# A change to a kernel

A Trainium2 kernel in raw Bass. Each change is traced through the code before it is run; then its result is given, and at the end why.

## The inputs

From the reference program:

~~~python
D_MODEL = 2048
BATCH = 1
SEQ = 256
DEPTH = 1
HEAD_DIM = 128
RET_HEADS = (D_MODEL // 2) // HEAD_DIM
ATT_Q_HEADS = (D_MODEL // 2) // HEAD_DIM
ATT_KV_HEADS = ATT_Q_HEADS // 4
RET_WIDTH = RET_HEADS * HEAD_DIM
ATT_WIDTH = ATT_Q_HEADS * HEAD_DIM
KV_WIDTH = ATT_KV_HEADS * HEAD_DIM
MIX_WIDTH = RET_WIDTH + ATT_WIDTH
IN_WIDTH = 4 * RET_WIDTH + ATT_WIDTH + 2 * KV_WIDTH
D_FF = 256 * ((8 * D_MODEL // 3 + 255) // 256)
CHUNK = 128
WINDOW = 128
ROPE_THETA = 500000.0
ROPE_DIM = HEAD_DIM // 4
RET_THETA = 10000.0
EPS = 1e-6
kernel_name = "hybrid_retention_swa_sink_macaron"
_drawn_inputs = setup_inputs
def setup_inputs(seed: int = 0) -> dict:
    key = jax.random.key(seed)
    ks = jax.random.split(key, 16)
    f32 = jnp.float32
    nrm = lambda k, shape, scale: jax.random.normal(k, shape, f32) * scale
    gain = lambda k, shape: 1.0 + 0.02 * jax.random.normal(k, shape, f32)
    return {
        "x": jax.random.normal(ks[0], (BATCH, SEQ, D_MODEL), f32),
        "ffn1_norm": gain(ks[1], (DEPTH, D_MODEL)),
        "ffn1_w_gate": nrm(ks[2], (DEPTH, D_MODEL, D_FF), D_MODEL ** -0.5),
        "ffn1_w_up": nrm(ks[3], (DEPTH, D_MODEL, D_FF), D_MODEL ** -0.5),
        "ffn1_w_down": nrm(ks[4], (DEPTH, D_FF, D_MODEL), D_FF ** -0.5),
        "mix_norm": gain(ks[5], (DEPTH, D_MODEL)),
        "w_in": nrm(ks[6], (DEPTH, D_MODEL, IN_WIDTH), D_MODEL ** -0.5),
        "q_norm": gain(ks[7], (DEPTH, HEAD_DIM)),
        "k_norm": gain(ks[8], (DEPTH, HEAD_DIM)),
        "attn_sinks": nrm(ks[9], (DEPTH, ATT_Q_HEADS), 1.0),
        "w_out": nrm(ks[10], (DEPTH, MIX_WIDTH, D_MODEL), MIX_WIDTH ** -0.5),
        "ffn2_norm": gain(ks[11], (DEPTH, D_MODEL)),
        "ffn2_w_gate": nrm(ks[12], (DEPTH, D_MODEL, D_FF), D_MODEL ** -0.5),
        "ffn2_w_up": nrm(ks[13], (DEPTH, D_MODEL, D_FF), D_MODEL ** -0.5),
        "ffn2_w_down": nrm(ks[14], (DEPTH, D_FF, D_MODEL), D_FF ** -0.5),
    }
def setup_inputs(seed=0):
    import zlib
    import numpy as np
    out = dict(_drawn_inputs(seed))
    spreads = {}
    factors = {'ffn1_norm': 5.308,
     'mix_norm': 3.346,
     'q_norm': 8.0,
     'k_norm': 8.0,
     'attn_sinks': 95.372,
     'ffn2_norm': 7.962}
    for name, (base, spread) in spreads.items():
        noise = np.random.default_rng([zlib.crc32(name.encode()), seed]).standard_normal(out[name].shape)
        drawn = base * np.exp(spread * noise) if base else spread * noise
        out[name] = __import__('jax').numpy.asarray(drawn.astype(out[name].dtype))
    for name, factor in factors.items():
        out[name] = (out[name] * factor).astype(out[name].dtype)
    return out
~~~

## The kernel

This version passes the check below. Parts that the changes do not touch are left out, as marked.

~~~python
from contextlib import ExitStack
import concourse.bass as bass
from concourse import mybir
F32 = mybir.dt.float32
F32R = mybir.dt.float32r
ACT = mybir.ActivationFunctionType
ALU = mybir.AluOpType
AX_X = mybir.AxisListType.X
P = 128
EPS = 1e-6
NEG = -1e30
D_MODEL = 2048
SEQ = 256
D_FF = 5632
HD = 128
ROPE = 32
NTOK = SEQ // P
UW = 512
KT = UW // P
KG = D_MODEL // UW
NG = D_MODEL // UW
CH = D_FF // UW
HEADS = UW // HD
RAW = 4
SPLIT = 3
LEAD = SPLIT - 1
MIX = [("in", "kv", 5120), ("in", "qa0", 4096), ("in", "qa1", 4608),
# ... lines 28 to 30 left out
CHUNK_OF = {name: s for s, (_, name, _) in enumerate(MIX)}
OUTS = [name for kind, name, _ in MIX if kind == "out"]
FFN_UNITS = CH * (2 * KG + NG)
MIX_UNITS = 4 * len(MIX)
FIRST = {"ffn1": 0, "mix": FFN_UNITS, "ffn2": FFN_UNITS + MIX_UNITS}
# ... lines 36 to 40 left out
STATS = ["ka", "qa0", "qa1", "y r0", "y r1"]
Z_VECTOR = ["kv", "qa0", "qa1", "qr0", "kr0", "qr1", "kr1"]
Z_SCALAR = ["vr0", "gr0", "vr1", "gr1"]
AFTER = {3: ["ka"], 5: ["T ka"], 7: ["qa0"], 9: ["T qa0"], 10: ["S1 a0"], 11: ["S0 a0"],
         13: ["PT1 a0", "qa1"], 14: ["PT0 a0"], 15: ["PV a0", "qr0"], 16: ["T qa1"], 17: ["S1 a1"],
         18: ["S0 a1"], 19: ["T qr0", "kr0"], 20: ["PT1 a1"], 21: ["PT0 a1"], 22: ["PV a1"],
# ... lines 47 to 53 stand in the diff
        def sb(name, shape, dt=F32):
            return ctx.enter_context(nc.sbuf_tensor(name, shape, dt))
        def sem(name):
            return ctx.enter_context(nc.semaphore(name))
        raw = sb("raw", [P, RAW, KT, UW])
        w_hi = sb("w_hi", [P, SPLIT, KT, UW], F32R)
        w_lo = sb("w_lo", [P, SPLIT, KT, UW], F32R)
        xs = sb("xs", [P, NTOK, D_MODEL])
        hT_hi = sb("hT_hi", [P, KG, KT * SEQ], F32R)
        hT_lo = sb("hT_lo", [P, KG, KT * SEQ], F32R)
        aT_hi = sb("aT_hi", [P, 2, KT * SEQ], F32R)
        aT_lo = sb("aT_lo", [P, 2, KT * SEQ], F32R)
        gate_s = sb("gate_s", [P, NTOK * UW])
        act_s = sb("act_s", [P, NTOK * UW])
        table = sb("table", [P, D_MODEL])
        rows = sb("rows", [P, 2, NTOK * UW])
        square = sb("square", [P, NTOK * UW])
# ... lines 71 to 77 left out
        va = sb("va", [P, NTOK, 2 * HD])
        vr = sb("vr", [P, NTOK, UW])
        const = sb("const", [P, C_ALL])
        qgain = sb("qgain", [P, HD])
        kgain = sb("kgain", [P, HD])
        sink = sb("sink", [P, 2 * HEADS])
        ssq = sb("ssq", [P, NTOK, NG])
        nst = sb("nst", [P, 4 * NTOK])
        hst = sb("hst", [P, 4, 2 * HEADS])
        sst = sb("sst", [P, 8, HEADS])
# ... lines 88 to 94 stand in the diff
        lo_done = sem("lo_done")
        unit_done = sem("unit_done")
# ... lines 97 to 103 stand in the diff
        silu_done = sem("silu_done")
        act_ready = sem("act_ready")
        aT_raw = sem("aT_raw")
        aT_hi_done = sem("aT_hi_done")
        aT_lo_done = sem("aT_lo_done")
        mT_hi_done = sem("mT_hi_done")
        half_done = sem("half_done")
        sum_room = sem("sum_room")
        z_free_v = sem("z_free_v")
        z_free_s = sem("z_free_s")
        work_ready = sem("work_ready")
        work_free = sem("work_free")
        rows_ready = sem("rows_ready")
        head_sq = sem("head_sq")
        head_mean = sem("head_mean")
        head_root = sem("head_root")
        score_max = sem("score_max")
        exp_done = sem("exp_done")
        v_copied = sem("v_copied")
# ... lines 123 to 130 stand in the diff
        decays = table[:, :].rearrange("p (h n) -> p h n", n=SEQ)
        pair = [banks[:, 0:2, :], banks[:, 2:4, :]]
# ... lines 133 to 138 stand in the diff
            return w.rearrange("o (g k p) (c n) -> (o g) c p k n", k=KT, p=P, n=UW)
        def by_rows(w):
            return w.rearrange("o (c k p) (g n) -> (o c) g p k n", k=KT, p=P, n=UW)
        def base(phase):
            return 0 if phase == "ffn1" else CH
        def sums_before(phase):
            return {"ffn1": 0, "mix": 2 * NG * CH, "ffn2": 2 * NG * (CH + len(OUTS))}[phase]
        def up_to(names, name):
            return names.index(name) + 1
# ... lines 148 to 157 stand in the diff
                sp.dma_start(raw[:, slot, :, :], src).then_inc(raw_landed[slot], 16)
            def load_ffn(phase):
                gate, up, down = ffn[phase]
                gate, up, down = by_columns(gate), by_columns(up), by_rows(down)
# ... lines 162 to 175 stand in the diff
                        load(None, g % RAW, gate[g, c], first + g)
                    for g in range(KG):
                        load(None, g % RAW, up[g, c], first + KG + g)
                    for g in range(NG):
                        load(None, g % RAW, down[c - 1, g], first + 2 * KG + g)
                for g in range(NG):
                    u = u0 + FFN_UNITS - NG + g
                    load(u, u % RAW, down[CH - 1, g])
            load_ffn("ffn1")
            win, wout = by_columns(w_in), by_rows(w_out)
            for s, (kind, name, at) in enumerate(MIX):
                for g in range(4):
# ... lines 188 to 203 stand in the diff
                left_hi, left_lo = left
                for k in range(KT):
                    cols = slice((k * NTOK + t) * P, (k * NTOK + t + 1) * P)
                    for n, (a, b) in enumerate(((left_hi, w_hi), (left_hi, w_lo), (left_lo, w_hi))):
                        last = pe.matmul(to, a[:, cols], b[:, slot, k, :],
# ... lines 209 to 211 left out
            def columns(u, slot, g, to):
                pe.wait_ge(lo_done, u + 1)
                left = hT_hi[:, g, :], hT_lo[:, g, :]
                for t in range(NTOK):
                    last = product(slot, left, t, to[:, t, :], g == 0, g == KG - 1)
                last.then_inc(unit_done, 1)
            def transpose(to, of, n):
                for i in range(n):
                    last = pe.transpose(to(i), of(i), ident)
                return last
            def rows_sum(u, slot, which, first_sum, to):
                pe.wait_ge(lo_done, u + 1)
                left = aT_hi[:, which, :], aT_lo[:, which, :]
                pe.wait_ge(sum_room, first_sum + 1)
                product(slot, left, 0, to[0], True, True).then_inc(half_done, 1)
# ... lines 227 to 247 stand in the diff
                of = lambda i: act_s[:, ((i % 2) * KT + i // 2) * P:((i % 2) * KT + i // 2 + 1) * P]
                transpose(at, of, KT * NTOK).then_inc(aT_raw, 1)
# ... lines 250 to 257 stand in the diff
                    u = u0 + 2 * KG + (c - 1) * 12
                    done = base(phase) + c
                    pe.wait_ge(silu_done, done)
                    for g in range(KG):
                        columns(u + g, (2 * KG + g) % SPLIT, g, pair[0])
                        if g == 1:
                            activation_transposes(phase, c - 1)
                    pe.wait_ge(aT_lo_done, done)
                    for g in range(KG):
                        columns(u + KG + g, (3 * KG + g) % SPLIT, g, pair[1])
                    for g in range(NG):
                        s = sums_before(phase) + 2 * NG * (c - 1) + 2 * g
                        rows_sum(u + 2 * KG + g, (4 * KG + g) % SPLIT, 0, s,
                                 [sums[:, (2 * g) % 4, :], sums[:, (2 * g + 1) % 4, :]])
                activation_transposes(phase, CH - 1)
                pe.wait_ge(aT_lo_done, base(phase) + CH)
                for g in range(NG):
# ... lines 275 to 280 stand in the diff
            def head_transposes(name, of_buffer, n):
                use("T " + name)
                pe.wait_ge(rows_ready, up_to(ROWS, name))
                at = lambda i: work[:, i * P:(i + 1) * P]
                of = lambda i: rows[:, of_buffer, ((i % 2) * n + i // 2) * P:((i % 2) * n + i // 2 + 1) * P]
                transpose(at, of, n * NTOK).then_inc(work_ready, 1)
            def scores1(a):
                use(f"S1 a{a}")
                for h in range(HEADS):
                    last = pe.matmul(work[:, h * SEQ:(h + 1) * SEQ], qT[:, h, P:SEQ], kaT[:, a, :],
                                     start=True, stop=True)
                last.then_inc(work_ready, 1)
            def scores0(a):
                use(f"S0 a{a}")
                for h in range(HEADS):
                    last = pe.matmul(work[:, h * P:(h + 1) * P], qT[:, h, 0:P], kaT[:, a, 0:P],
                                     start=True, stop=True)
                last.then_inc(work_ready, 1)
            def attend(a):
                use(f"PV a{a}")
                pe.wait_ge(v_copied, 1)
                cols = slice(a * HD, (a + 1) * HD)
                for h in range(HEADS):
# ... lines 304 to 306 left out
                    last = pe.matmul(work[:, h * SEQ + P:(h + 1) * SEQ], va[:, 1, cols], t1[:, 2 * h + 1, :],
                                     start=False, stop=True)
                last.then_inc(work_ready, 1)
            def retain1(r):
                use(f"R1 r{r}")
                for h in range(HEADS):
                    last = pe.matmul(work[:, h * SEQ:(h + 1) * SEQ], krT[:, h, 0:P], qT[:, h, :],
                                     start=True, stop=True)
                last.then_inc(work_ready, 1)
            def retain0(r):
                use(f"R0 r{r}")
                for h in range(HEADS):
                    last = pe.matmul(work[:, h * P:(h + 1) * P], krT[:, h, P:SEQ], qT[:, h, P:SEQ],
                                     start=True, stop=True)
                last.then_inc(work_ready, 1)
            def retention_rows(r):
                use(f"Y r{r}")
                pe.wait_ge(z_free_s, up_to(Z_SCALAR, f"vr{r}"))
                for h in range(HEADS):
                    cols = slice(h * HD, (h + 1) * HD)
# ... lines 327 to 329 left out
                    last = pe.matmul(y1, t0[:, h, :], vr[:, 1, cols], start=False, stop=True)
                last.then_inc(work_ready, 1)
# ... lines 332 to 364 left out
            def pair_free(s):
# ... lines 366 to 368 left out
                if kind == "out":
                    pe.wait_ge(sum_room, 4 + sums_before("mix") + 2 * NG * OUTS.index(name) + 6)
                elif name in Z_VECTOR:
                    pe.wait_ge(z_free_v, up_to(Z_VECTOR, name))
                else:
                    pe.wait_ge(z_free_s, up_to(Z_SCALAR, name))
            def multiply_mixer():
                u0 = FIRST["mix"]
                pe.wait_ge(silu_done, CH)
# ... lines 378 to 401 stand in the diff
            multiply_mixer()
            multiply_ffn("ffn2", 2)
        @block.scalar
        def _(act):
            def split_hi(u, slot, raw_slot, loads):
                act.wait_ge(raw_landed[raw_slot], 16 * loads)
                act.wait_ge(unit_done, u - SPLIT + 1)
                act.activation(w_hi[:, slot, :, :], raw[:, raw_slot, :, :], ACT.Copy).then_inc(hi_done, 1)
            def split(u):
                if u < UNITS:
                    if u < SPLIT:
                        act.wait_ge(raw_landed[u % RAW], 16)
                        act.activation(w_hi[:, u, :, :], raw[:, u, :, :], ACT.Copy).then_inc(hi_done, 1)
# ... lines 415 to 450 stand in the diff
                    for j in range(12):
                        i = 2 * KG + j + LEAD
                        split_hi(u + j + LEAD, i % SPLIT, i % RAW, (c - 1) * (12 // RAW) + (u0 + i) // RAW + 1)
                        if j == 1:
                            split_activation(phase, c - 1)
                        if j == KG - 1:
                            silu(phase, c, u + j)
                split_activation(phase, CH - 1)
# ... lines 459 to 465 stand in the diff
                act.wait_ge(work_ready, up_to(WORK, name))
            def root(name, n=NTOK * HEADS):
                act.wait_ge(head_mean, up_to(STATS, name))
                act.activation(hst[:, 2, 0:n], hst[:, 1, 0:n], ACT.Sqrt).then_inc(head_root, 1)
# ... lines 470 to 475 left out
            def copy_work(name, to, n):
                wait_work(name)
                act.activation(to, work[:, 0:n], ACT.Copy).then_inc(work_free, 1)
            def side(what):
                kind, _, name = what.partition(" ")
# ... lines 481 to 493 stand in the diff
                    copy_work(what, to[:, :, :].rearrange("p h n -> p (h n)"), 2 * SEQ if name == "ka" else HEADS * SEQ)
                elif kind == "S1":
                    exps(2 * int(name[1]) + 1, int(name[1]), s1, SEQ)
                elif kind == "S0":
                    exps(2 * int(name[1]) + 2, int(name[1]), s0, P)
                elif kind == "PT1":
                    copy_work(what, t1[:, :, :].rearrange("p h n -> p (h n)"), 2 * HEADS * P)
                elif kind == "PT0":
                    copy_work(what, t0[:, :, :].rearrange("p h n -> p (h n)"), HEADS * P)
                elif kind in ("PV", "TY"):
                    wait_work(what)
                    act.activation(aT_hi[:, int(name[1]), :], work, ACT.Copy).then_inc(mT_hi_done, 1)
                elif what in ("vr0", "vr1"):
# ... lines 507 to 513 stand in the diff
                    root("y " + name)
                elif what in ("gr0", "gr1"):
                    z_done(what)
                    if what == "gr0":
# ... lines 518 to 539 stand in the diff
            links = [0]
            def mark(ins):
                links[0] += 1
                ins.then_inc(chain, 1)
            def settle():
                dve.wait_ge(chain, links[0])
            def split_lo(u, slot, raw_slot):
                dve.wait_ge(hi_done, u + 1)
                dve.tensor_tensor(w_lo[:, slot, :, :], raw[:, raw_slot, :, :], w_hi[:, slot, :, :].bitcast(F32),
                                  ALU.subtract).then_inc(lo_done, 1)
# ... lines 550 to 581 stand in the diff
                        dve.wait_ge(half_done, (sums_before(phase) + s) // 2 + 1)
                    else:
                        dve.wait_ge(unit_done, u + 1)
                    part = xs[:, t, g * UW:(g + 1) * UW]
                    dve.scalar_tensor_tensor(out=part, in0=to[t], scalar=scale, in1=part, op0=ALU.mult,
                                             op1=ALU.add).then_inc(sum_room, 1)
            def split_activation(phase, c, which=0):
                dve.wait_ge(aT_hi_done, base(phase) + c + 1)
                dve.tensor_tensor(aT_lo[:, which, :], flat(pair[1]), aT_hi[:, which, :].bitcast(F32),
                                  ALU.subtract).then_inc(aT_lo_done, 1)
# ... lines 592 to 602 stand in the diff
                    u = u0 + 2 * KG + (c - 1) * 12
                    for j in range(12):
                        i = 2 * KG + j + LEAD
                        split_lo(u + j + LEAD, i % SPLIT, i % RAW)
# ... lines 607 to 610 left out
                        if j >= 2 * KG:
                            g = j - 2 * KG
                            dve.wait_ge(half_done, sums_before(phase) // 2 + NG * (c - 1) + g + 1)
                            for t in range(NTOK):
                                if t == 1:
                                    dve.wait_ge(unit_done, u + j + 1)
                                part = xs[:, t, g * UW:(g + 1) * UW]
                                dve.scalar_tensor_tensor(out=part, in0=sums[:, (2 * g + t) % 4, :], scalar=0.5,
                                                         in1=part, op0=ALU.mult, op1=ALU.add).then_inc(sum_room, 1)
                split_activation(phase, CH - 1)
                for g in range(NG):
                    u = u0 + FFN_UNITS - NG + g
# ... lines 623 to 628 stand in the diff
                if ROWS.index(name):
                    dve.wait_ge(rows_ready, ROWS.index(name))
            def head_stats(name, n):
                dve.wait_ge(head_sq, up_to(STATS, name))
                mark(dve.tensor_reduce(hst[:, 0, 0:n], square[:, 0:n * HD].rearrange("p (h d) -> p h d", d=HD),
# ... lines 634 to 640 left out
            def each(a, n, d):
                return a.unsqueeze(2).to_broadcast([P, n, d])
            def norm_heads(name, heads, gain, buf, last_use):
                n = NTOK * heads
                z = pair[CHUNK_OF["kv" if name == "ka" else name] % 2][:, :, 0:heads * HD]
                out_rows = rows[:, buf, 0:n * HD]
                if last_use:
# ... lines 648 to 656 stand in the diff
                mark(dve.tensor_tensor(rf, rf, gain[:, :].unsqueeze(1).to_broadcast([P, n, HD]), ALU.mult))
                settle()
                half = ROPE // 2
                turned = act_s[:, 0:n * ROPE].rearrange("p (t h d) -> p t h d", t=NTOK, h=heads)
                over = lambda a, w: a.unsqueeze(2).to_broadcast([P, NTOK, heads, w])
                mark(dve.tensor_tensor(turned[:, :, :, 0:half], r4[:, :, :, half:ROPE],
# ... lines 663 to 668 left out
                dve.tensor_tensor(r4[:, :, :, 0:ROPE], r4[:, :, :, 0:ROPE], turned, ALU.add).then_inc(rows_ready, 1)
            def rotate_heads(name, buf, last_use):
                z = pair[CHUNK_OF[name] % 2].rearrange("p t (h d) -> p t h d", d=HD)
                dve.wait_ge(unit_done, FIRST["mix"] + 4 * CHUNK_OF[name] + 4)
# ... lines 673 to 682 left out
                dve.tensor_tensor(turned[:, :, :, half:HD], z[:, :, :, 0:half],
                                  over(sin_r[:, :, half:HD], half), ALU.mult).then_inc(z_free_v, 1)
# ... lines 685 to 687 left out
            def softmax(what, k, a, s, width, masked):
                wait_work(what)
                own_rows(what.replace("S", "P"))
                dve.scalar_tensor_tensor(out=s[:, :, :], in0=work[:, 0:HEADS * width].rearrange("p (h n) -> p h n", n=width),
                                         scalar=float(HD) ** -0.5,
                                         in1=masked.unsqueeze(1).to_broadcast([P, HEADS, width]),
                                         op0=ALU.mult, op1=ALU.add).then_inc(work_free, 1)
# ... lines 695 to 701 left out
                dve.tensor_tensor(sst[:, 3, :], sinks4, sst[:, 1, :], ALU.subtract).then_inc(score_max, 1)
                dve.wait_ge(exp_done, k)
                mark(dve.tensor_tensor(sst[:, 6, :], sst[:, 4, :], sst[:, 5, :], ALU.add))
                settle()
                mark(dve.reciprocal(sst[:, 7, :], sst[:, 6, :]))
                settle()
                dve.tensor_tensor(s[:, :, :], s[:, :, :], each(sst[:, 7, :], HEADS, width),
# ... lines 709 to 715 stand in the diff
            def side(what):
# ... lines 717 to 722 stand in the diff
                elif what == "qa1":
                    norm_heads("qa1", HEADS, qgain, 0, "T qa0")
                elif what == "qr0":
                    rotate_heads(what, 1, None)
                elif what == "kr0":
# ... lines 728 to 738 left out
                elif kind in ("PV", "TY"):
                    dve.wait_ge(mT_hi_done, up_to(OUTS, name))
                    dve.tensor_tensor(aT_lo[:, int(name[1]), :], work, aT_hi[:, int(name[1]), :].bitcast(F32),
                                      ALU.subtract).then_inc(work_free, 1)
# ... lines 743 to 746 left out
                elif kind == "Y":
# ... lines 748 to 750 left out
                    dve.tensor_tensor(rows[:, buf, :].rearrange("p (h d) -> p h d", d=HD),
                                      work.rearrange("p (h d) -> p h d", d=HD),
                                      each(hst[:, 3, :], NTOK * HEADS, HD), ALU.mult).then_inc(work_free, 1)
                elif what in ("gr0", "gr1"):
                    buf = {"gr0": 1, "gr1": 0}[what]
                    dve.wait_ge(z_free_s, up_to(Z_SCALAR, what))
                    dve.wait_ge(work_free, up_to(WORK, "Y " + what[1:]))
                    dve.tensor_tensor(rows[:, buf, :], rows[:, buf, :], gate_s[:, :], ALU.mult).then_inc(rows_ready, 1)
            def mixer_side():
                for t in range(MIX_UNITS):
                    split(FIRST["mix"] + t + LEAD)
                    s, g = divmod(t, 4)
                    kind, name, _ = MIX[s]
                    if kind == "out":
# ... lines 765 to 779 stand in the diff
    f32 = np.float32
    def rotary(dim, theta):
        inv = f32(theta) ** (-np.arange(0, dim, 2, dtype=f32) / f32(dim))
        ang = np.arange(SEQ, dtype=f32)[:, None] * inv[None, :]
        cos, sin = np.cos(ang), np.sin(ang)
        both = np.concatenate([cos, cos], 1), np.concatenate([-sin, sin], 1)
# ... lines 786 to 792 stand in the diff
    return const, np.ascontiguousarray(decay.transpose(1, 0, 2).reshape(P, -1).astype(f32))
_INS = ["x", "ffn1_norm", "mix_norm", "ffn2_norm", "ffn1_w_gate", "ffn1_w_up", "ffn1_w_down",
        "ffn2_w_gate", "ffn2_w_up", "ffn2_w_down", "w_in", "w_out", "q_norm", "k_norm", "attn_sinks"]
def kernel(**inputs):
    import numpy as np
    import concourse.bacc as bacc
    from concourse.bass_utils import run_bass_kernel_spmd
    const, decay = tables()
# ... lines 801 to 811 left out
~~~

## The check

Each version is built for the chip and then run in the instruction-level simulator with its race detector on. The run must end, and the outputs must be finite and agree with the reference within bounds. A version can fail by a data race, a semaphore race, a deadlock, NaN or inf, wrong values, a read of memory that it has not written, or a refusal by the build. The simulator fills memory that was never written with NaN and refuses most reads of bytes that still belong to an earlier tile.

## Change 1, to the kernel above

~~~diff
--- before.py
+++ after.py
@@ -47,7 +47,7 @@
          23: ["T kr0", "vr0"], 24: ["R1 r0"], 25: ["R0 r0"], 26: ["Y r0"], 31: ["gr0"], 33: ["TY r0"],
          35: ["qr1"], 37: ["T qr1"], 39: ["kr1"], 41: ["T kr1"], 42: ["R1 r1"], 43: ["R0 r1"],
          47: ["vr1"], 48: ["Y r1"], 51: ["gr1"], 53: ["TY r1"]}
-C_ID, C_COS, C_SIN, C_COSA, C_SINA, C_MASK = 0, 128, 384, 640, 704, 768
+C_ID, C_COSA, C_SINA, C_MASK, C_TURN = 0, 128, 192, 256, 512
 C_ALL = 1024
 def build(nc, x, gains, ffn, w_in, w_out, q_norm, k_norm, sinks, consts, decay, out):
     with ExitStack() as ctx:
@@ -88,7 +88,9 @@
         spare = sb("spare", [P, 4])
         banks = ctx.enter_context(nc.psum_tensor("banks", [P, 8, UW], F32))
         x_landed = [sem(f"x_landed{n}") for n in range(NG)]
-        table_landed = sem("table_landed")
+        gain_landed = [sem(f"gain_landed{g}") for g in range(KG)]
+        decay_landed = sem("decay_landed")
+        ident_landed = sem("ident_landed")
         const_landed = sem("const_landed")
         raw_landed = [sem(f"raw_landed{s}") for s in range(RAW)]
         hi_done = sem("hi_done")
@@ -97,7 +99,8 @@
         squared = sem("squared")
         mean_ready = sem("mean_ready")
         root_ready = sem("root_ready")
-        normed = sem("normed")
+        gained = sem("gained")
+        rms_ready = sem("rms_ready")
         hT_raw = sem("hT_raw")
         hT_hi_done = sem("hT_hi_done")
         hT_lo_done = sem("hT_lo_done")
@@ -123,8 +126,9 @@
         chain = sem("chain")
         stored = sem("stored")
         ident = const[:, C_ID:C_ID + P]
-        cos_r = const[:, C_COS:C_COS + NTOK * HD].rearrange("p (t d) -> p t d", t=NTOK)
-        sin_r = const[:, C_SIN:C_SIN + NTOK * HD].rearrange("p (t d) -> p t d", t=NTOK)
+        turn = const[:, C_TURN:C_TURN + NTOK * 2 * HD].rearrange("p (t c d) -> p t c d", t=NTOK, c=2)
+        cos_r, sin_r = turn[:, :, 0, :], turn[:, :, 1, :]
+        rms = nst[:, 6:8]
         cos_a = const[:, C_COSA:C_COSA + NTOK * ROPE].rearrange("p (t d) -> p t d", t=NTOK)
         sin_a = const[:, C_SINA:C_SINA + NTOK * ROPE].rearrange("p (t d) -> p t d", t=NTOK)
         mask = const[:, C_MASK:C_MASK + SEQ]
@@ -133,6 +137,8 @@
         sums = banks[:, 4:8, :]
         work = banks[:, 6:8, :].rearrange("p b n -> p (b n)")
         flat = lambda a: a.rearrange("p b n -> p (b n)")
+        def norm_banks(n, g):
+            return sums[:, 2 * g - 2:2 * g, :] if n == 0 and g in (1, 2) else pair[1]
         x_d = x.rearrange("o (t p) n -> p (o t) n", p=P)
         out_d = out.rearrange("o (t p) n -> p (o t) n", p=P)
         def by_columns(w):
@@ -148,10 +154,16 @@
         block = ctx.enter_context(nc.Block())
         @block.sync
         def _(sp):
-            for n in range(NG):
-                sp.dma_start(xs[:, :, n * UW:(n + 1) * UW], x_d[:, :, n * UW:(n + 1) * UW]).then_inc(x_landed[n], 16)
-            sp.dma_start(table[:, :], gains[0][0].partition_broadcast(P)).then_inc(table_landed, 16)
-            sp.dma_start(const[:, :], consts).then_inc(const_landed, 16)
+            def load_x(g):
+                sp.dma_start(xs[:, :, g * UW:(g + 1) * UW], x_d[:, :, g * UW:(g + 1) * UW]).then_inc(x_landed[g], 16)
+            def load_gain(n, g):
+                cols = slice(g * UW, (g + 1) * UW)
+                sp.dma_start(table[:, cols], gains[n][0, cols].partition_broadcast(P)).then_inc(gain_landed[g], 16)
+            load_x(0)
+            load_gain(0, 0)
+            sp.dma_start(const[:, 0:P], consts[:, 0:P]).then_inc(ident_landed, 16)
+            load_x(1)
+            load_gain(0, 1)
             def load(u, slot, src, at=None):
                 if at is not None or u >= RAW:
                     sp.wait_ge(lo_done, (u if at is None else at) - RAW + 1)
@@ -162,14 +174,19 @@
                 u0 = FIRST[phase]
                 for g in range(KG):
                     load(u0 + g, g % RAW, gate[g, 0])
+                    if phase == "ffn1" and g + 2 < KG:
+                        load_x(g + 2)
+                        load_gain(0, g + 2)
                 for g in range(KG):
                     load(u0 + KG + g, g % RAW, up[g, 0])
                 if phase == "ffn1":
+                    sp.dma_start(const[:, P:C_ALL], consts[:, P:C_ALL]).then_inc(const_landed, 16)
                     sp.dma_start(qgain[:, :], q_norm[0].partition_broadcast(P)).then_inc(const_landed, 16)
                     sp.dma_start(kgain[:, :], k_norm[0].partition_broadcast(P)).then_inc(const_landed, 16)
                     sp.dma_start(sink[:, :], sinks[0].partition_broadcast(P)).then_inc(const_landed, 16)
-                    sp.wait_ge(normed, NTOK * KG)
-                    sp.dma_start(table[:, :], gains[1][0].partition_broadcast(P)).then_inc(table_landed, 16)
+                    sp.wait_ge(gained, KG)
+                    for g in range(KG):
+                        load_gain(1, g)
                 with sp.Fori(1, CH) as c:
                     first = u0 + 2 * KG + (c - 1) * 12
                     for g in range(KG):
@@ -188,16 +205,19 @@
                     u = FIRST["mix"] + 4 * s + g
                     load(u, u % RAW, win[g, at // UW] if kind == "in" else wout[at // UW, g])
                 if name == "qa0":
-                    sp.wait_ge(normed, 2 * NTOK * KG)
-                    sp.dma_start(table[:, :], decay).then_inc(table_landed, 16)
+                    sp.wait_ge(gained, 2 * KG)
+                    sp.dma_start(table[:, :], decay).then_inc(decay_landed, 16)
                 if name == "r0":
                     sp.wait_ge(work_free, up_to(WORK, "R0 r1"))
-                    sp.dma_start(table[:, :], gains[2][0].partition_broadcast(P)).then_inc(table_landed, 16)
+                    for g in range(KG):
+                        load_gain(2, g)
             load_ffn("ffn2")
             for g in range(NG):
-                sp.wait_ge(sum_room, 4 + sums_before("ffn2") + 2 * NG * (CH - 1) + 2 * (g + 1))
-                sp.dma_start(out_d[:, :, g * UW:(g + 1) * UW], xs[:, :, g * UW:(g + 1) * UW]).then_inc(stored, 16)
-            sp.wait_ge(stored, 16 * NG)
+                for t in range(NTOK):
+                    sp.wait_ge(sum_room, 4 + sums_before("ffn2") + 2 * NG * (CH - 1) + 2 * g + t + 1)
+                    cols = slice(g * UW, (g + 1) * UW)
+                    sp.dma_start(out_d[:, t, cols], xs[:, t, cols]).then_inc(stored, 16)
+            sp.wait_ge(stored, 16 * NG * NTOK)
         @block.tensor
         def _(pe):
             def product(slot, left, t, to, start, stop):
@@ -227,21 +247,23 @@
                 pe.wait_ge(sum_room, first_sum + 2)
                 product(slot, left, 1, to[1], True, True).then_inc(unit_done, 1)
             def norm_transposes(n, g):
-                done = n * KG + g
-                pe.wait_ge(normed, NTOK * (done + 1))
-                if done >= 2:
-                    pe.wait_ge(hT_lo_done, done - 1)
-                at = lambda i: sums[:, 2 * (g % 2) + i // 4, (i % 4) * P:(i % 4 + 1) * P]
+                pe.wait_ge(gained, n * KG + g + 1)
+                if n and g or n == 0 and g == 3:
+                    pe.wait_ge(hT_lo_done, n * KG + g if n else 1)
+                at = lambda i: flat(norm_banks(n, g))[:, i * P:(i + 1) * P]
                 of = lambda i: rows[:, g % 2, ((i % 2) * KT + i // 2) * P:((i % 2) * KT + i // 2 + 1) * P]
                 transpose(at, of, KT * NTOK).then_inc(hT_raw, 1)
-            def first_chunk(n, u0, to):
-                norm_transposes(n, 0)
-                norm_transposes(n, 1)
+            def first_chunk(n, u0):
                 for g in range(KG):
+                    if n == 0 and g == 0:
+                        norm_transposes(0, 0)
+                        norm_transposes(0, 1)
                     pe.wait_ge(hT_lo_done, n * KG + g + 1)
-                    columns(u0 + g, (u0 + g) % SPLIT, g, to)
-                    if g + 2 < KG:
-                        norm_transposes(n, g + 2)
+                    columns(u0 + g, (u0 + g) % SPLIT, g, pair[0])
+                    if n == 0 and g + 2 < KG:
+                        norm_transposes(0, g + 2)
+                    if n and g == 0:
+                        norm_transposes(n, KG - 1)
             def activation_transposes(phase, c, which=0):
                 pe.wait_ge(act_ready, base(phase) + c + 1)
                 at = lambda i: flat(pair[1])[:, i * P:(i + 1) * P]
@@ -250,8 +272,8 @@
             def multiply_ffn(phase, n):
                 u0 = FIRST[phase]
                 if phase == "ffn1":
-                    pe.wait_ge(const_landed, 16)
-                first_chunk(n, u0, pair[0])
+                    pe.wait_ge(ident_landed, 16)
+                first_chunk(n, u0)
                 for g in range(KG):
                     columns(u0 + KG + g, (u0 + KG + g) % SPLIT, g, pair[1])
                 with pe.Fori(1, CH) as c:
@@ -275,6 +297,8 @@
                     u = u0 + FFN_UNITS - NG + g
                     s = sums_before(phase) + 2 * NG * (CH - 1) + 2 * g
                     rows_sum(u, u % SPLIT, 0, s, [sums[:, (2 * g) % 4, :], sums[:, (2 * g + 1) % 4, :]])
+                    if phase == "ffn1" and g:
+                        norm_transposes(1, g - 1)
             def use(name):
                 if WORK.index(name):
                     pe.wait_ge(work_free, WORK.index(name))
@@ -378,24 +402,24 @@
                 for s, (kind, name, _) in enumerate(MIX):
                     pair_free(s)
                     if s == 0:
-                        norm_transposes(1, 0)
-                        norm_transposes(1, 1)
+                        first_chunk(1, u0)
                     if kind == "out":
                         pe.wait_ge(work_free, up_to(WORK, {"a": "PV ", "r": "TY "}[name[0]] + name))
                     for g in range(4):
                         t = 4 * s + g
                         u = u0 + t
                         if kind == "in":
-                            if s == 0:
-                                pe.wait_ge(hT_lo_done, KG + g + 1)
-                            columns(u, u % SPLIT, g, pair[s % 2])
-                            if s == 0 and g + 2 < KG:
-                                norm_transposes(1, g + 2)
+                            if s:
+                                columns(u, u % SPLIT, g, pair[s % 2])
                         else:
                             two = pair[s % 2] if g % 2 == 0 else sums[:, 0:2, :]
                             rows_sum(u, u % SPLIT, {"a0": 0, "a1": 1, "r0": 0, "r1": 1}[name],
                                      sums_before("mix") + 2 * NG * OUTS.index(name) + 2 * g,
                                      [two[:, 0, :], two[:, 1, :]])
+                            if name == "r1" and g:
+                                if g == 1:
+                                    pe.wait_ge(sum_room, 4 + sums_before("mix") + 2 * NG * OUTS.index("r0") + 6)
+                                norm_transposes(2, g - 1)
                         for what in AFTER.get(t, ()):
                             side(what)
             multiply_ffn("ffn1", 0)
@@ -415,36 +439,47 @@
                     else:
                         split_hi(u, u % SPLIT, u % RAW, u // RAW + 1)
             def square_x(n, g):
+                if n:
+                    act.wait_ge(sum_room, 4 + sums_before(["", "mix", "ffn2"][n]) - 2 * (NG - 1 - g))
                 for t in range(NTOK):
                     if n or g or t:
                         act.wait_ge(squared, (n * NG + g) * NTOK + t)
                     act.activation(square[:, 0:UW], xs[:, t, g * UW:(g + 1) * UW], ACT.Square,
                                    accum_out=ssq[:, t, g:g + 1]).then_inc(squared, 1)
-            def square_final_x(phase, s):
-                act.wait_ge(sum_room, 4 + sums_before(phase) + s + 2)
-                square_x(1 if phase == "ffn1" else 2, s // 2 % NG)
-            def norm(n, early):
+            def split_norm(n, g):
+                act.wait_ge(hT_raw, n * KG + g + 1)
+                act.activation(hT_hi[:, g, :], flat(norm_banks(n, g)), ACT.Copy).then_inc(hT_hi_done, 1)
+            def root_x(n):
                 act.wait_ge(mean_ready, n + 1)
                 act.activation(nst[:, 4:6], nst[:, 2:4], ACT.Sqrt).then_inc(root_ready, 1)
-                for g in range(KG):
-                    if g < len(early):
-                        split(early[g])
-                    act.wait_ge(hT_raw, n * KG + g + 1)
-                    act.activation(hT_hi[:, g, :], flat(sums[:, 2 * (g % 2):2 * (g % 2) + 2, :]),
-                                   ACT.Copy).then_inc(hT_hi_done, 1)
+            def after_norm_unit(n, g):
+                if g:
+                    split_norm(n, g - 1)
+                square_x(n, g)
+            def after_first_unit(n, g):
+                if n and g == 0:
+                    split_norm(n, KG - 1)
+                    root_x(n)
             def split_activation(phase, c, which=0):
                 act.wait_ge(aT_raw, base(phase) + c + 1)
                 act.activation(aT_hi[:, which, :], flat(pair[1]), ACT.Copy).then_inc(aT_hi_done, 1)
+            def scaled(to, z, func, cols=UW):
+                for t in range(NTOK):
+                    last = act.activation(to[:, t * cols:(t + 1) * cols], z[:, t, :], func, scale=rms[:, t:t + 1])
+                return last
             def silu(phase, c, u):
                 act.wait_ge(unit_done, u + 1)
                 if phase == "ffn2" or not isinstance(c, int):
                     act.wait_ge(act_ready, base(phase) + c)
-                act.activation(gate_s[:, :], flat(pair[0]), ACT.Silu).then_inc(silu_done, 1)
+                scaled(gate_s[:, :], pair[0], ACT.Silu).then_inc(silu_done, 1)
             def ffn_side(phase):
-                u0 = FIRST[phase]
+                u0, n = FIRST[phase], 0 if phase == "ffn1" else 2
                 for i in range(2 * KG):
                     split(u0 + i + LEAD)
+                    if i < KG:
+                        after_first_unit(n, i)
                     if i == KG - 1:
+                        act.wait_ge(rms_ready, n + 1)
                         silu(phase, 0, u0 + i)
                 with act.Fori(1, CH) as c:
                     u = u0 + 2 * KG + (c - 1) * 12
@@ -459,7 +494,7 @@
                 for g in range(NG):
                     split(u0 + FFN_UNITS - NG + g + LEAD)
                     if phase == "ffn1":
-                        square_final_x(phase, 2 * NG * (CH - 1) + 2 * g)
+                        after_norm_unit(1, g)
             def z_done(name):
                 act.wait_ge(unit_done, FIRST["mix"] + 4 * CHUNK_OF[name] + 4)
             def wait_work(name):
@@ -481,13 +516,15 @@
                 if what == "ka":
                     z_done("kv")
                     z = pair[CHUNK_OF["kv"] % 2]
-                    act.activation(va[:, :, :], z[:, :, 2 * HD:4 * HD], ACT.Copy).then_inc(v_copied, 1)
-                    act.activation(square[:, 0:4 * HD].rearrange("p (t n) -> p t n", t=NTOK),
-                                   z[:, :, 0:2 * HD], ACT.Square).then_inc(head_sq, 1)
+                    act.wait_ge(rms_ready, 2)
+                    act.wait_ge(squared, 2 * NG * NTOK)
+                    scaled(va[:, :, :].rearrange("p t n -> p (t n)"), z[:, :, 2 * HD:4 * HD], ACT.Copy,
+                           2 * HD).then_inc(v_copied, 1)
+                    scaled(square[:, 0:4 * HD], z[:, :, 0:2 * HD], ACT.Square, 2 * HD).then_inc(head_sq, 1)
                     root("ka", 4)
                 elif what in ("qa0", "qa1"):
                     z_done(what)
-                    act.activation(square[:, :], flat(pair[CHUNK_OF[what] % 2]), ACT.Square).then_inc(head_sq, 1)
+                    scaled(square[:, :], pair[CHUNK_OF[what] % 2], ACT.Square).then_inc(head_sq, 1)
                     root(what)
                 elif kind == "T":
                     to = {"ka": kaT, "kr0": krT, "kr1": krT}.get(name, qT)
@@ -507,7 +544,8 @@
                     z_done(what)
                     if what == "vr1":
                         wait_work("Y r0")
-                    act.activation(vr[:, :, :], pair[CHUNK_OF[what] % 2], ACT.Copy).then_inc(z_free_s, 1)
+                    scaled(vr[:, :, :].rearrange("p t n -> p (t n)"), pair[CHUNK_OF[what] % 2],
+                           ACT.Copy).then_inc(z_free_s, 1)
                 elif kind == "Y":
                     wait_work(what)
                     act.activation(square[:, :], work, ACT.Square).then_inc(head_sq, 1)
@@ -518,22 +556,28 @@
                         act.wait_ge(act_ready, CH)
                     else:
                         act.wait_ge(rows_ready, up_to(ROWS, "y r0"))
-                    act.activation(gate_s[:, :], flat(pair[CHUNK_OF[what] % 2]), ACT.Silu).then_inc(z_free_s, 1)
+                    scaled(gate_s[:, :], pair[CHUNK_OF[what] % 2], ACT.Silu).then_inc(z_free_s, 1)
             def mixer_side():
                 for t in range(MIX_UNITS):
                     split(FIRST["mix"] + t + LEAD)
                     for what in AFTER.get(t, ()):
                         side(what)
+                    if t < KG:
+                        after_first_unit(1, t)
                     if t // 4 == CHUNK_OF["r1"]:
-                        square_final_x("mix", 2 * NG * (len(OUTS) - 1) + 2 * (t % 4))
+                        after_norm_unit(2, t % 4)
+            split(0)
+            split_norm(0, 0)
+            split_norm(0, 1)
+            split(1)
             for g in range(NG):
                 act.wait_ge(x_landed[g], 16)
                 square_x(0, g)
-            norm(0, range(LEAD))
+                if g >= 2:
+                    split_norm(0, g)
+            root_x(0)
             ffn_side("ffn1")
-            norm(1, ())
             mixer_side()
-            norm(2, ())
             ffn_side("ffn2")
         @block.vector
         def _(dve):
@@ -550,32 +594,35 @@
             def split(u):
                 if u < UNITS:
                     split_lo(u, u % SPLIT, u % RAW)
-            def norm(n, early):
+            def apply_gain(n, g):
+                dve.wait_ge(gain_landed[g], 16 * (n + 1))
+                if g >= 2:
+                    dve.wait_ge(hT_raw, n * KG + g - 1)
+                if n:
+                    dve.wait_ge(sum_room, 4 + sums_before(["", "mix", "ffn2"][n]) - 2 * (NG - 1 - g))
+                cols = slice(g * UW, (g + 1) * UW)
+                dve.tensor_tensor(rows[:, g % 2, :].rearrange("p (t n) -> p t n", t=NTOK), xs[:, :, cols],
+                                  table[:, cols].unsqueeze(1).to_broadcast([P, NTOK, UW]),
+                                  ALU.mult).then_inc(gained, 1)
+            def low_norm(n, g):
+                dve.wait_ge(hT_hi_done, n * KG + g + 1)
+                dve.tensor_tensor(hT_lo[:, g, :], flat(norm_banks(n, g)), hT_hi[:, g, :].bitcast(F32),
+                                  ALU.subtract).then_inc(hT_lo_done, 1)
+            def rms_of_x(n):
                 dve.wait_ge(squared, NTOK * NG * (n + 1))
                 mark(dve.tensor_reduce(nst[:, 0:2], ssq[:, :, :], AX_X, ALU.add))
                 settle()
                 dve.tensor_scalar(nst[:, 2:4], nst[:, 0:2], 1.0 / D_MODEL, EPS, ALU.mult, ALU.add).then_inc(mean_ready, 1)
                 dve.wait_ge(root_ready, n + 1)
-                mark(dve.reciprocal(nst[:, 6:8], nst[:, 4:6]))
-                settle()
-                dve.wait_ge(table_landed, [16, 32, 64][n])
-                def low(g):
-                    dve.wait_ge(hT_hi_done, n * KG + g + 1)
-                    dve.tensor_tensor(hT_lo[:, g, :], flat(sums[:, 2 * (g % 2):2 * (g % 2) + 2, :]),
-                                      hT_hi[:, g, :].bitcast(F32), ALU.subtract).then_inc(hT_lo_done, 1)
-                for g in range(KG):
-                    if g >= 2:
-                        dve.wait_ge(hT_raw, n * KG + g - 1)
-                    for t in range(NTOK):
-                        dve.scalar_tensor_tensor(out=rows[:, g % 2, t * UW:(t + 1) * UW],
-                                                 in0=xs[:, t, g * UW:(g + 1) * UW], scalar=nst[:, 6 + t:7 + t],
-                                                 in1=table[:, g * UW:(g + 1) * UW], op0=ALU.mult,
-                                                 op1=ALU.mult).then_inc(normed, 1)
-                    if g < len(early):
-                        split(early[g])
-                    if g >= 1:
-                        low(g - 1)
-                low(KG - 1)
+                dve.reciprocal(rms, nst[:, 4:6]).then_inc(rms_ready, 1)
+            def after_norm_unit(n, g):
+                apply_gain(n, g)
+                if g:
+                    low_norm(n, g - 1)
+            def after_first_unit(n, g):
+                if n and g == 0:
+                    low_norm(n, KG - 1)
+                    rms_of_x(n)
             def add_sums(phase, u, g, s, to, scale):
                 for t in range(NTOK):
                     if t == 0:
@@ -592,11 +639,17 @@
             def multiply_up(phase, c, u):
                 dve.wait_ge(unit_done, u + 1)
                 dve.wait_ge(silu_done, base(phase) + c + 1)
-                dve.tensor_tensor(act_s[:, :], flat(pair[1]), gate_s[:, :], ALU.mult).then_inc(act_ready, 1)
+                for t in range(NTOK):
+                    cols = slice(t * UW, (t + 1) * UW)
+                    last = dve.scalar_tensor_tensor(out=act_s[:, cols], in0=pair[1][:, t, :], scalar=rms[:, t:t + 1],
+                                                    in1=gate_s[:, cols], op0=ALU.mult, op1=ALU.mult)
+                last.then_inc(act_ready, 1)
             def ffn_side(phase):
                 u0 = FIRST[phase]
                 for i in range(2 * KG):
                     split(u0 + i + LEAD)
+                    if i < KG:
+                        after_first_unit(0 if phase == "ffn1" else 2, i)
                     if i == 2 * KG - 1:
                         multiply_up(phase, 0, u0 + i)
                 with dve.Fori(1, CH) as c:
@@ -623,6 +676,8 @@
                     split(u + LEAD)
                     add_sums(phase, u, g, 2 * NG * (CH - 1) + 2 * g,
                              [sums[:, (2 * g) % 4, :], sums[:, (2 * g + 1) % 4, :]], 0.5)
+                    if phase == "ffn1":
+                        after_norm_unit(1, g)
             def wait_work(name):
                 dve.wait_ge(work_ready, up_to(WORK, name))
             def own_rows(name):
@@ -648,9 +703,13 @@
                     wait_work(last_use)
                 own_rows(name)
                 head_stats(name, n)
+                mark(dve.tensor_tensor(hst[:, 0, 0:n].rearrange("p (t h) -> p t h", t=NTOK),
+                                       hst[:, 3, 0:n].rearrange("p (t h) -> p t h", t=NTOK),
+                                       rms.unsqueeze(2).to_broadcast([P, NTOK, heads]), ALU.mult))
+                settle()
                 r4 = out_rows.rearrange("p (t h d) -> p t h d", t=NTOK, h=heads)
                 dve.tensor_tensor(r4, z.rearrange("p t (h d) -> p t h d", d=HD),
-                                  hst[:, 3, 0:n].rearrange("p (t h) -> p t h", t=NTOK).unsqueeze(3)
+                                  hst[:, 0, 0:n].rearrange("p (t h) -> p t h", t=NTOK).unsqueeze(3)
                                   .to_broadcast([P, NTOK, heads, HD]), ALU.mult).then_inc(z_free_v, 1)
                 dve.wait_ge(z_free_v, up_to(Z_VECTOR, "kv" if name == "ka" else name))
                 rf = out_rows.rearrange("p (h d) -> p h d", d=HD)
@@ -709,7 +768,7 @@
                                   ALU.mult).then_inc(rows_ready, 1)
             def decayed(what, r, to, width):
                 wait_work(what)
-                dve.wait_ge(table_landed, 48)
+                dve.wait_ge(decay_landed, 16)
                 dve.tensor_tensor(to[:, :, :].rearrange("p a n -> p (a n)").rearrange("p (h n) -> p h n", h=HEADS),
                                   work[:, 0:HEADS * width].rearrange("p (h n) -> p h n", n=width),
                                   decays[:, r * HEADS:(r + 1) * HEADS, 0:width], ALU.mult).then_inc(work_free, 1)
@@ -717,6 +776,9 @@
                 kind, _, name = what.partition(" ")
                 if what == "ka":
                     dve.wait_ge(const_landed, 64)
+                    dve.wait_ge(rms_ready, 2)
+                    for t in range(NTOK):
+                        mark(dve.tensor_scalar(turn[:, t, :, :], turn[:, t, :, :], rms[:, t:t + 1], None, ALU.mult))
                     norm_heads("ka", 2, kgain, 0, None)
                 elif what == "qa0":
                     norm_heads("qa0", HEADS, qgain, 0, "T ka")
@@ -765,15 +827,27 @@
                         two = pair[s % 2] if g % 2 == 0 else sums[:, 0:2, :]
                         add_sums("mix", FIRST["mix"] + t, g, 2 * NG * OUTS.index(name) + 2 * g,
                                  [two[:, 0, :], two[:, 1, :]], 1.0)
+                    if t < KG:
+                        after_first_unit(1, t)
+                    if name == "r1":
+                        after_norm_unit(2, g)
                     for what in AFTER.get(t, ()):
                         side(what)
             for i in range(4):
                 dve.memset(spare[:, i:i + 1], 0.0).then_inc(sum_room, 1)
-            norm(0, range(LEAD))
+            for g in range(KG):
+                dve.wait_ge(x_landed[g], 16)
+                apply_gain(0, g)
+                if g == 1:
+                    split(0)
+                    low_norm(0, 0)
+                    low_norm(0, 1)
+                    split(1)
+                if g >= 2:
+                    low_norm(0, g)
+            rms_of_x(0)
             ffn_side("ffn1")
-            norm(1, ())
             mixer_side()
-            norm(2, ())
             ffn_side("ffn2")
 def tables():
     import numpy as np
@@ -786,7 +860,9 @@
         return [a.reshape(NTOK, P, dim).transpose(1, 0, 2).reshape(P, NTOK * dim) for a in both]
     i, j = np.arange(P)[:, None], np.arange(SEQ)[None, :]
     mask = np.where((j > i) & (j <= P + i), 0.0, NEG)
-    const = np.concatenate([np.eye(P), *rotary(HD, 10000.0), *rotary(ROPE, 500000.0), mask], 1).astype(f32)
+    cos, sin = (a.reshape(P, NTOK, HD) for a in rotary(HD, 10000.0))
+    turn = np.stack([cos, sin], 2).reshape(P, -1)
+    const = np.concatenate([np.eye(P), *rotary(ROPE, 500000.0), mask, turn], 1).astype(f32)
     gamma = 1.0 - 2.0 ** (-5.0 - np.arange(2 * HEADS))
     ago = j - i
     decay = np.where(ago >= 0, gamma[:, None, None] ** np.maximum(ago, 0), 0.0) * HD ** -0.5
~~~

### Trace

1. The hunks, in the diff's order.
 - Constants: columns are renumbered, with `C_TURN` at 512.
 - Semaphores: `gain_landed[g]`, `decay_landed`, `ident_landed`, `gained` and `rms_ready` replace `table_landed` and `normed`.
 - Views: `turn`, `rms` = `nst[:, 6:8]`, and `norm_banks`.
 - SP: x, gain and const loads are split and moved; stores go per token half.
 - PE: `norm_transposes` and `first_chunk` are moved and rebanked; parts of norms 1 and 2 now sit inside the ffn1 tail and the r1 units.
 - ACT: `square_x`, `split_norm`, `root_x` and `scaled`.
 - DVE: `apply_gain`, `low_norm`, `rms_of_x`, `multiply_up`, an extra product in `norm_heads`, and scaling of `turn`.
 - Host: const table order.

2. Const layout. Identity is 128 wide, the rotary tables are 64 + 64, the mask is 256 and turn is 2*2*128 = 512, so the offsets are 0, 128, 192, 256, 512 and the total is 1024. The host stacks cos and sin on axis 2 after t, which matches "p (t c d)". `const_landed` receives four DMAs (the rest of const, two gains, sink), so 64 is the full sum. PE waits on `ident_landed` 16 for columns 0 to 127. This closes.

3. Can two gain loads satisfy one wait in mixed fashion? `load_gain(1, g)` follows `gained` >= 4, and each of those products waited for 16. The decay load follows `gained` >= 8, hence all 32s. Gain 2 follows `work_free` up to R0 r1, after `decayed` waited on `decay_landed`. `apply_gain(2, g)` waits 48. Each DMA pair is separated by an observed wait, and table is never overwritten before its readers.

4. Startup cycle. DVE does gains 0 and 1, lo(0), low 0 and 1, lo(1). ACT does hi(0), split_norm 0 and 1, hi(1). PE does transposes 0 and 1, then columns 0, transposes 2, columns 1, transposes 3. `apply_gain(0, 3)` needs `hT_raw` 2, and low_norm(0,2) needs ACT's split after `hT_raw` 3, given by transposes 2, which need only `gained` 3. Columns 2 needs `lo_done` 3, issued after `rms_of_x(0)`, which needs `hT_hi_done` 4 and so transposes 3; those precede columns 2 on PE. SP loads x 2 and 3 after gate loads that have no wait. No cycle.

5. Banks for n = 0: g=0 uses banks 2 and 3, g=1 uses 4 and 5, g=2 uses 6 and 7, g=3 uses 2 and 3 after `hT_lo_done` 1. That count is low_norm(0,0), whose own wait covers the ACT read. Up columns write pair[1] only after `hT_lo_done` 4. Rows buffers: gain 2 waits `hT_raw` 1, gain 3 waits 2. These are right.

6. ffn1 tail. Does `apply_gain(1, g)` wait for a count it can reach? After `add_sums` for g the count is 4 + 80 + 2(g+1) = 86 + 2g, and the wait is 4 + 88 - 2(3-g) = 86 + 2g. It is exact and comes from earlier instructions on the same queue. ACT's `square_x(1, g)` uses the same number.
 PE runs transposes (1,0), (1,1), (1,2) after rows_sum g = 1, 2, 3. Pair[1] was released by `aT_lo_done` base + CH. Transposes (1,1) wait `hT_lo_done` 5, given by low_norm(1,0) at DVE step 1. `apply_gain(1,2)` waits 5 and g=3 waits 6, both reached earlier on PE. hT is rewritten only after `hT_raw`, behind the last up columns.

7. Mixer start. Columns 0 needs `hT_lo_done` 5, then transposes (1,3) wait for 7, which low_norm(1,2) gives at DVE tail step 3. Unit 0's side on both engines does the last split, then the RMS handshake: `squared` 16, `mean_ready` 2, `root_ready` 2. Columns 3 waits 8. Pair[1] is next written by qa0 on PE, after that 8. T ka uses banks 6 and 7, last read by ffn1 tail adds; it waits `rows_ready`, behind them on DVE.

8. The r1 units, taking 15 chunks from 60 = 11 inputs plus 4 outputs. r0 is chunk 13 and uses pair[1] for even g; r1 uses pair[0]. Transposes (2,0) wait for r0's sum_room + 6, which covers both halves of its g=2. The following ones wait for 9, 10, 11 of `hT_lo_done`, each given one step earlier. ffn2's columns 0 overwrites pair[0], read by the r1 g=2 add: PE already waited `gained` 11, and `apply_gain(2,2)` itself waited for that add. Banks 4 and 5 of the r1 g=3 add are freed before `gained` 12, which transposes (2,3) need. PSUM closes; the Trainium skill's PSUM page asks for separation by bank and quadrant, and each switch of engine has a semaphore.

9. rows in r1: buffer 0 was read by TY r1 transposes. PE's r1 units wait `work_free` for TY r1, and DVE's add waits `half_done` from them, before `apply_gain(2,0)`. After norm 1, ka rewrites rows[0] only after `head_sq`, behind unit 3 and hence transposes (1,2) and (1,3).

10. Is `rms` read too early? ffn silu 0 waits `rms_ready` n+1 (1 and 3), and `multiply_up` follows `silu_done`. In the mixer both engines wait 2 at ka. Overwrite: DVE's reciprocal follows `root_ready`, issued by ACT after its silu or gr1 reads; ScalarE is strict FIFO as the Trainium skill's PSUM page states. `ssq` is rewritten by ACT only after it waited `mean_ready`, behind the reduce.

11. `square`: ka now writes it after square_x(1,3), and the added `squared` >= 16 orders that pair. For n = 2 the `sum_room` wait lies behind y r1's statistics on DVE. `scaled` writes two disjoint halves and increments on the last; readers rely on the FIFO order of that engine. `multiply_up` does likewise on DVE.

12. Values. The gain commutes with the per-token factor, so z*rms is the normed projection. Gate uses silu(rms*z) and up multiplies by rms. v is scaled; q and k attention heads square the scaled z, then multiply by head reciprocal times rms. Is the product's operand settled? The passing code read `hst[:, 3]` straight after `head_stats`; the interior settle is left out, but the new result is marked and settled. qr and kr get rms once each, through cos and sin scaled once at ka. gr uses scale. z order (t h) matches hst.

13. Turn scaling increments chain twice; the following settle counts all links, so the later rotate reads are ordered. Legality: `scalar_tensor_tensor` in `multiply_up` has one PSUM tensor input; scales are fp32 [P,1] in SBUF; ScalarE takes such a scale. No SBUF buffer grows.

14. Stores: t half waits 4 + base + 2g + t + 1, exactly its own add; the final wait is 16*8 = 128 for eight DMAs.

15. Forecast: no fault remains. The riskiest access is the norm-2 transposes into pair[1] during r1, closed by `sum_room` for r0 plus 6; next is the reuse of pair[0] at ffn2's start, closed by `gained` 11. Residual doubt lies in the left-out rotate and head-statistics lines.

Verdict before the run: it passes the check (chance of passing: 86 in 100).

### Result

The version passed the check.

## Why change 1 passed

A near version failed with a data race:

~~~text
RaceCondition: Single-core race (core 0)
READ(xs) without proper synchronization with prior op WRITE(xs) which is DVE instruction #269, but this READ is only synchronized with DVE instructions through #265.
Prior Instruction I-4533 : DVE TensorScalarPtr wait:S[half_done]>=43 out=[dt.float32@xs_set+1024:[[4096, 128], [1, 512]]] in=[dt.float32@banks_set+2048:[[4096, 128], [1, 512]], 0.5, dt.float32@xs_set+1024:[[4096, 128], [1, 512]]] op0=AluOpType.mult reverse0=False op1=AluOpType.add reverse1=False apply_transpose=False is_tensor_scalar_addr=False is_scalar_tensor_tensor=True is_tensor_tensor_scan=False negate_second_output=False  update:S[sum_room]++1
[cut]
~~~

From that version to this one:

~~~diff
--- before.py
+++ after.py
@@ -599,5 +599,5 @@
                 if g >= 2:
                     dve.wait_ge(hT_raw, n * KG + g - 1)
-                elif n:
+                if n:
                     dve.wait_ge(sum_room, 4 + sums_before(["", "mix", "ffn2"][n]) - 2 * (NG - 1 - g))
                 cols = slice(g * UW, (g + 1) * UW)
~~~

The change moves the reads of `xs` for the next norm right behind the adds that write it. In the ffn1 tail, `add_sums` writes slice g and `apply_gain(1, g)` reads it next on the same engine. The `sum_room` wait in `apply_gain` keeps this right. Its count, 4 + 88 - 2(3 - g) = 86 + 2g, is exactly the count after both halves of add g.

The near version had `elif n:`, so g >= 2 waited only on `gain_landed[g]` and `hT_raw`. For n = 1, g = 2 the `hT_raw` count is 5, given by the transposes of slice 0, which say nothing of add 2. The message names that add: `half_done` >= 43 is (80 + 4) // 2 + 1, and `xs_set+1024` is slice 2, half 0. It gives the writer as DVE #269 and says the read is ordered only through #265. It prints no reader in the uncut part; `apply_gain(1, 2)` is the likely one.

The deciding rule is that queue order on VectorE does not make a read after a write safe. The message shows it, and the Trainium skill's VectorE page states it for trn2.

The earlier kernel read `xs` in `norm(1, ())` only after `squared` reached 16, and ACT had waited on `sum_room` before its squares.

The trace in hindsight. The forecast was right. Step 6 decided it: its count of 86 + 2g for both the add and the wait recounts correctly. It tested whether the wait could be met, and did not say that the wait is what makes the same-engine read of `xs` safe; step 15 ranked other accesses as riskiest. Step 8's "15 chunks" and "r0 is chunk 13" rest on the left-out `MIX` lines. Step 12's interior of `head_stats` is left out too. The pass settles, for the simulator, the doubt about the left-out rotate and head-statistics lines.

To carry over. When a change puts a VectorE read of a buffer directly behind VectorE writes of it, check for every loop index that a semaphore wait covers the last write. A branch such as `elif` can drop that wait for some indices, and another engine's count may stand for older work.
